# Recurrent token mixing, convolution and spatial gating, then a routed expert layer

A Trainium2 kernel in raw Bass, and a series of changes to it. Each change is traced through the code, then its result is given.

The kernel projects 512 tokens of width 1024 on the tensor engine, with weight tiles in a four-slot ring and results alternating between the two `proj` banks, and feeds a convolution, a spatial gate and four head pairs of a chunked recurrence. A layer norm, a sigmoid router and index tables follow. The last part runs 32 + `more` expert passes of 64 token slots each: pool gathers half-rows into `xe`, pe transposes them and multiplies by the expert weights, act applies Silu and the gate, dve adds the kept rows and normalises `x2`, and pool scatters the result. The statistics of a pass cross partition halves through a small pe product into `pair`, which pe issues one pass later. Counting semaphores order everything; `s_base`, `s_stat`, `s_ye` and `s_yp` begin with one extra count.

## The inputs

The reference program's inputs, by name, type and shape:

~~~text
x: float32 [1, 512, 1024]
w_in_first: float32 [1024, 5792]
w_in_rest: float32 [0, 1024, 5824]
rwkv_mu: float32 [1, 1696]
rwkv_mu_vres: float32 [0, 32]
rwkv_w0: float32 [1, 512]
rwkv_w_up: float32 [1, 32, 512]
rwkv_a0: float32 [1, 512]
rwkv_a_up: float32 [1, 32, 512]
rwkv_g_up: float32 [1, 96, 512]
rwkv_v0: float32 [0, 512]
rwkv_v_up: float32 [0, 32, 512]
rwkv_k_k: float32 [1, 512]
rwkv_k_a: float32 [1, 512]
rwkv_r_k: float32 [1, 8, 64]
rwkv_gn_g: float32 [1, 512]
rwkv_gn_b: float32 [1, 512]
rwkv_w_o: float32 [1, 512, 1024]
sgu_ln_g: float32 [1, 256]
sgu_ln_b: float32 [1, 256]
sgu_w: float32 [1, 4, 128, 128]
sgu_b: float32 [1, 4, 128]
sgu_w_o: float32 [1, 256, 1024]
conv_dw: float32 [1, 31, 256]
conv_db: float32 [1, 256]
conv_ln_g: float32 [1, 256]
conv_ln_b: float32 [1, 256]
conv_w_o: float32 [1, 256, 1024]
w_out: float32 [1, 1024, 1024]
ln1_g: float32 [1, 1024]
ln1_b: float32 [1, 1024]
router_w: float32 [1024, 32]
router_b: float32 [32]
moe_w_gate: float32 [1, 32, 1024, 512]
moe_w_up: float32 [1, 32, 1024, 512]
moe_w_down: float32 [1, 32, 512, 1024]
ln2_g: float32 [1, 1024]
ln2_b: float32 [1, 1024]
~~~

## The kernel

This version passes the check below. Parts that the changes do not touch are left out, as marked.

~~~python
from contextlib import ExitStack
import numpy as np
import concourse.bass as bass
from concourse import mybir
F32 = mybir.dt.float32
I32 = mybir.dt.int32
U32 = mybir.dt.uint32
ALU = mybir.AluOpType
ACT = mybir.ActivationFunctionType
AX_X = mybir.AxisListType.X
ADD, SUB, MUL, MAX = ALU.add, ALU.subtract, ALU.mult, ALU.max
P = 128
T, D = 512, 1024
KT = D // P
TT = T // P
HD = 64
RW = 512
HP = RW // P
LORA_W, LORA_A, LORA_G = 32, 32, 96
SGU = 256
CONV, TAPS = 256, 31
OFF_WL = 3 * RW
OFF_GL = OFF_WL + LORA_W + LORA_A
OFF_SGU = OFF_GL + LORA_G
OFF_CONV = OFF_SGU + 2 * SGU
OFF_GATE = OFF_CONV + 2 * CONV
ALPHA = 2 ** 0.25
LN_EPS, GN_EPS = 1e-5, 64e-5
DECAY_SCALE = float(np.exp(-0.5))
N_EXP, GROUPS, TOPK, FE = 32, 4, 2, 512
PER_GROUP = N_EXP // GROUPS
SLOTS = 64
MORE = T * TOPK // SLOTS - 1
PASSES = N_EXP + MORE + 1
GU = KT * 2 * FE
WD = FE // P * D
CHUNK = 2 * 2 * FE
NCH = (GU + WD) // CHUNK
BIG = 1e30
MU, W0, A0, KK_, KA_, RK_, GNG, GNB, CDB, CLG, CLB, CDW = 0, 14, 18, 22, 26, 30, 34, 38, 42, 44, 46, 48
N_PAR = CDW + 2 * TAPS
CONSTS = {}
# ... lines 43 to 72 left out
TABLE = constant_table()
FILL = {"prep": 13, "turned": 2, "scores": 5, "solve": 1, "chain": 1, "y": 3, "var": 0}
EARLY_FILL = {"v_norm": 8, "conv_sum": 8, "conv_sq": 4, "conv_norm": 12}
CHUNKS = T // HD
GATE_TILES, EARLY = 3 * D // P, 4
PAIR_GATES = (GATE_TILES - EARLY) // HP
FILL["var"] = PAIR_GATES * KT - sum(v * {"chain": CHUNKS - 1, "solve": 5}.get(k, 1) for k, v in FILL.items())
assert FILL["var"] >= 0 and sum(EARLY_FILL.values()) == EARLY * KT and (GATE_TILES - EARLY) % HP == 0
def column_tiles():
    tiles = [(OFF_CONV + P * i, P) for i in range(4)]
    tiles += [(OFF_SGU + SGU + P * i, P) for i in range(2)]
    tiles += [(OFF_SGU + P * i, P) for i in range(2)]
    tiles += [(OFF_WL, LORA_W + LORA_A), (OFF_GL, LORA_G)]
    tiles += [(OFF_GATE + P * g, P) for g in range(EARLY)]
    g = EARLY
    for hp in range(HP):
        tiles += [(RW * n + P * hp, P) for n in range(3)]
        tiles += [(OFF_GATE + P * (g + i), P) for i in range(PAIR_GATES)]
        g += PAIR_GATES
    return tiles
TILES = column_tiles()
RING = 4
V_TILES = (4, 5)
def phase_after(tile):
    if tile < 4:
        return tile + 1
    if tile < 6:
        return 8
    return tile + 3
class Gates:
    def __init__(self):
        self.done = 0
    def step(self, n):
        first = self.done
        self.done += n
        return range(first, self.done)
def phase_of_gate(g):
    if g < EARLY:
        return 12 + g
    pair, n = divmod(g - EARLY, PAIR_GATES)
    return 12 + EARLY + (3 + PAIR_GATES) * pair + 3 + n
def program(nc, x_tok, xT, w_in, par, table, lora, rows, sgu_b, sgu_wT, w_o, w_out, router_w, zeros, w_gu, w_down, out):
    with ExitStack() as ctx:
        def sb(name, shape, dt=F32):
            return ctx.enter_context(nc.sbuf_tensor(name, shape, dt))
        def sem(name):
            return ctx.enter_context(nc.semaphore(name))
# ... lines 120 to 130 left out
        ARENA = 23100
# ... lines 132 to 134 left out
        proj = ctx.enter_context(nc.psum_tensor("proj", [P, 2, T], F32))
        bank = ctx.enter_context(nc.psum_tensor("bank", [P, 6, T], F32))
        def C(name):
            at, n = CONSTS[name]
            return const[:, at:at + n]
        def par_col(c):
            return par_sb[:, c:c + 1]
        CLG_S, GNG_S, EPS_CONV, EPS_GN, MU_LATE = N_PAR, N_PAR + 2, N_PAR + 6, N_PAR + 7, N_PAR + 8
        WL, HALF = (slice(0, LORA_W + LORA_A), slice(P // 2, P // 2 + LORA_W + LORA_A)), T // 2
        class Cut:
            def __init__(self, base):
                self.at = base
            def __call__(self, n, **split):
                v = arena[:, self.at:self.at + n]
                self.at += n
                assert self.at <= ARENA, self.at
                return v.rearrange(split["r"], **split["k"]) if split else v
# ... lines 152 to 154 left out
        PADDED = T + TAPS - 1
# ... lines 156 to 177 left out
        KS, VS = (slice(0, HD), slice(HD, P)), (slice(HD, P), slice(0, HD))
        def per_chunk(n):
            return cut(8 * n, r="p (h j n) -> p h j n", k=dict(h=2, j=TT))
        X0, Y0, Y1 = (per_chunk(P) for _ in range(3))
        V, AK = (per_chunk(HD) for _ in range(2))
        BR, KR = (per_chunk(P) for _ in range(2))
        L16, L16T, LX, ZT = (per_chunk(HD) for _ in range(4))
        E, ET = (arena[:, at:at + T].rearrange("p (h j n) -> p h j n", h=2, j=TT) for at in (8 * T, 10 * T))
# ... lines 186 to 199 left out
        SETS = 4
# ... lines 201 to 225 left out
        def late(where, flat, n):
            at = place[where]
            place[where] += n
            return flat[:, at:at + n]
# ... lines 230 to 249 left out
        x1_dram = nc.dram_tensor("x1_rows", (T * 2, D // 2), F32).ap()
        y_dram = nc.dram_tensor("y_rows", (T * 2, D // 2), F32).ap()
# ... lines 252 to 330 left out
            def chunk_src(e, c):
                n = c * CHUNK
                return w_gu[e, :, n:n + CHUNK] if n < GU else w_down[e, :, n - GU:n - GU + CHUNK]
            def load(b, c, e):
                sp.dma_start(w_chunk[b][c], chunk_src(e, c)).then_inc(s_w[b][c], 16)
# ... lines 336 to 365 left out
            def reload(e, b, used):
                for c in range(NCH):
                    sp.wait_ge(s_used, used + c + 2)
                    n = c * CHUNK
                    src = w_gu[bass.ds(e, 1), :, n:n + CHUNK] if n < GU else w_down[bass.ds(e, 1), :, n - GU:n - GU + CHUNK]
                    sp.dma_start(w_chunk[b][c], src.rearrange("a p n -> (a p) n")).then_inc(s_w[b][c], 16)
# ... lines 372 to 375 left out
        def _(pool):
# ... lines 377 to 422 left out
            def gather(p):
                pool.tensor_copy(idx_now[:, 0:1], idx_tab[:, bass.ds(p, 1)]).then_inc(s_idx, 1)
                pool.wait_ge(s_idx, p + 1)
                pool.sem_inc(s_begun, 1)
                pool.indirect_dma_start(xe, None, x1_dram, bass.IndirectOffsetOnAxis(ap=idx_now[:, 0:1], axis=0),
                                        bounds_check=last_half_row, oob_is_err=False).then_inc(s_xe, 16)
            def next_tokens(p):
                pool.wait_ge(s_xe, p * 16 + 16)
                pool.wait_ge(s_xeTp, p + 1)
                pool.wait_ge(s_xnow, p + 1)
                gather(p + 1)
            def lower_rows(p, first=False):
                pool.tensor_copy(up_now[:, 0:1], up_tab[:, bass.ds(p, 1)]).then_inc(s_up, 1)
                pool.wait_ge(s_up, p + 1)
                if not first:
                    pool.wait_ge(s_yst, p * 16)
                pool.sem_inc(s_begun, 1)
                pool.indirect_dma_start(y_low, None, y_dram, bass.IndirectOffsetOnAxis(ap=up_now[:, 0:1], axis=0),
                                        bounds_check=last_half_row, oob_is_err=False).then_inc(s_ylow, 16)
            def scatter_lower(p):
                pool.tensor_copy(low_now[:, 0:1], low_tab[:, bass.ds(p, 1)]).then_inc(s_low, 1)
                pool.wait_ge(s_low, p + 1)
                pool.wait_ge(s_ye, p + 2)
                pool.sem_inc(s_begun, 1)
                pool.indirect_dma_start(y_dram, bass.IndirectOffsetOnAxis(ap=low_now[:, 0:1], axis=0), y_e, None,
                                        bounds_check=last_half_row, oob_is_err=False).then_inc(s_yst, 16)
            def scatter_out(p, first=False):
                if not first:
                    pool.wait_ge(s_ost, p * 16)
                pool.tensor_copy(out_now[:, 0:1], up_tab[:, bass.ds(p, 1)]).then_inc(s_outidx, 1)
                pool.wait_ge(s_outidx, p + 1)
                pool.wait_ge(s_x2, p + 1)
                pool.sem_inc(s_begun, 1)
                pool.indirect_dma_start(out_dram, bass.IndirectOffsetOnAxis(ap=out_now[:, 0:1], axis=0), x2, None,
                                        bounds_check=last_half_row, oob_is_err=False).then_inc(s_ost, 16)
            def one_pass(p, first=False):
                next_tokens(p + 1)
                scatter_lower(p)
                scatter_out(p, first)
                pool.wait_ge(s_ylow, p * 16 + 16)
                lower_rows(p + 1)
            gather(0)
            pool.wait_ge(s_more, 1)
            pool.memset(y_low, 0.0).then_inc(s_xe0, 1)
            next_tokens(0)
            pool.wait_ge(s_xe0, 2)
            pool.wait_ge(s_y0, 16 * (T // SLOTS))
            lower_rows(0, first=True)
            one_pass(0, first=True)
            with pool.Fori(1, N_EXP - 1) as i:
                one_pass(i)
            more = pool.value_load(more_i[0:1, 0:1], min_val=0, max_val=MORE)
            with pool.If(more > 0):
                with pool.Fori(0, more) as i:
                    one_pass(i + (N_EXP - 1))
            scatter_out(more + (N_EXP - 1))
            pool.wait_ge(s_ost, more * 16 + 16 * N_EXP)
            pool.wait_ge(s_yst, more * 16 + 16 * (N_EXP - 1))
            pool.wait_ge(s_ylow, more * 16 + 16 * N_EXP)
            pool.wait_ge(s_xe, more * 16 + 16 * (N_EXP + 1))
        @block.scalar
        def _(act):
# ... lines 485 to 487 left out
            def take(out, func, rows_=P, **kw):
                ph = state_["phase"]
                act.wait_ge(s_proj, ph + 1)
                n = SGU if 4 <= ph < 8 else T
                act.activation(out, proj[0:rows_, ph % 2, 0:n], func, **kw).then_inc(s_projfree, 1)
                state_["phase"] += 1
            def take_raw(rows_=P):
                n = state_["raw"]
                if n == 0:
                    act.wait_ge(s_pads, 2)
                if n >= 2:
                    act.wait_ge(s_rawfree, n - 1)
                ph = state_["phase"]
                act.wait_ge(s_proj, ph + 1)
                act.activation(raw[0:rows_, n % 2, 1:T + 1], proj[0:rows_, ph % 2, :], ACT.Copy).then_inc(s_projfree, 1)
                state_["phase"] += 1
                state_["raw"] += 1
# ... lines 505 to 521 left out
            def evac_gates(n):
                for mm in gate.step(n):
                    if mm % KT == KT - 1:
                        g = mm // KT
                        assert state_["phase"] == phase_of_gate(g)
                        take(gates[:, g, :], ACT.Sigmoid)
            act.wait_ge(s_vstat, 1)
            act.activation(sgu_rs, sgu_rs, ACT.Sqrt).then_inc(s_vroot, 1)
            evac_gates(EARLY_FILL["v_norm"])
            act.wait_ge(s_lora, 2)
# ... lines 532 to 539 left out
            act.wait_ge(s_convvar, 1)
            act.activation(conv_rs, bank[:, 1, :], ACT.Sqrt, bias=par_col(EPS_CONV)).then_inc(s_convroot, 1)
            for i in range(2):
                act.wait_ge(s_convn, i + 1)
                act.wait_ge(s_scaled, 1)
                act.activation(conv_out[:, i, :], conv_sq[:, i, :], ACT.Silu, bias=par_col(CLB + i),
                               scale=par_col(CLG_S + i)).then_inc(s_convout, 1)
            evac_gates(EARLY_FILL["conv_norm"])
            act.wait_ge(s_early, 1)
            for hp in range(HP):
                take_raw()
                take_raw()
                act.wait_ge(s_z, hp + 1)
                act.activation(decay.rearrange("p (i t) -> p i t", i=2), bank[:, 0:2, 0:HALF], ACT.Sigmoid, bias=par_col(W0 + hp)).then_inc(s_decay, 1)
                act.activation(iclr.rearrange("p (i t) -> p i t", i=2), bank[:, 4:6, 0:HALF], ACT.Sigmoid, bias=par_col(A0 + hp)).then_inc(s_iclr, 1)
                act.wait_ge(s_cumlog, hp + 1)
                act.activation(cum, inv, ACT.Exp, scale=-DECAY_SCALE)
                act.activation(inv, inv, ACT.Exp, scale=DECAY_SCALE).then_inc(s_cum, 1)
                take_raw()
                act.wait_ge(s_ss, hp + 1)
                act.activation(norm, bank[:, 2, :], ACT.Sqrt).then_inc(s_norm, 1)
                evac_gates(FILL["prep"])
                act.wait_ge(s_tr, 4 * hp + 1)
# ... lines 563 to 570 left out
                def out(stage, *copies):
                    for g in range(2):
                        act.wait_ge(s_dm, 22 * hp + 2 * (stage - 1) + g + 1)
                        for dst, b in copies:
                            d = dst(g)
                            n = d.shape[-1]
                            ins = act.activation(d, bank[:, 3 * g + b, 0:TT * n].rearrange("p (j n) -> p j n", j=TT), ACT.Copy)
                        ins.then_inc(s_da, 1)
# ... lines 579 to 594 left out
                evac_gates(FILL["y"])
                act.wait_ge(s_var, hp + 1)
                act.activation(yrs, bank[:, 1, :], ACT.Sqrt, bias=par_col(EPS_GN)).then_inc(s_yroot, 1)
                evac_gates(FILL["var"])
            for c in range(TT + 1):
                if c < TT:
                    act.wait_ge(s_lnvar, c + 1)
                    act.activation(ln_rs[:, c:c + 1], ln_rs[:, c:c + 1], ACT.Sqrt).then_inc(s_lnroot, 1)
                if c:
                    act.wait_ge(s_x1Tp, c)
                    b = 2 * ((c - 1) % 2)
                    act.activation(x1T[:, (c - 1) % 2, :, :], bank[:, b:b + 2, :].rearrange("p b (k t) -> p (b k) t", k=4), ACT.Copy).then_inc(s_x1T, 1)
                    act.dma_start(x1_dram.rearrange("(t h) d -> t (h d)", h=2)[(c - 1) * P:c * P, :], x1[:, c - 1, :]).then_inc(s_x1st, 16)
            act.wait_ge(s_scp, 1)
            act.activation(scores[:, :, :], bank[:, 4, 0:TT * N_EXP].rearrange("p (c e) -> p c e", c=TT), ACT.Sigmoid).then_inc(s_score, 1)
            def keep_rows(p, n):
                act.wait_ge(s_xe, p * 16 + 16)
                act.activation(x_now[n], xe, ACT.Copy, scale=ALPHA).then_inc(s_xnow, 1)
            def one_pass(p, n, first=False):
                act.activation(warm[:, 1:2], warm[:, 0:1], ACT.Silu)
                act.wait_ge(s_hp, p + 1)
                act.activation(h_e, bank[:, 0, 0:FE // 2], ACT.Silu).then_inc(s_silu, 1)
                act.wait_ge(s_base, p + (2 if n is None else 1))
                keep_rows(p + 1, 0 if n is None else 1 - n)
                if first:
                    act.wait_ge(s_gains, 1)
                else:
                    act.wait_ge(s_yst, p * 16)
                    act.wait_ge(s_sum, p)
                act.wait_ge(s_yp, p + 2)
                act.activation(y_e, bank[:, 1, :], ACT.Copy, scale=gate_tab[:, bass.ds(p, 1)]).then_inc(s_ye, 1)
                act.activation(warm[:, 2:3], warm[:, 0:1], ACT.Sqrt)
                act.wait_ge(s_dev, p + 1)
                act.activation(half_rs[:, 2:3], pair[:, 1:2], ACT.Sqrt, bias=half_rs[:, 1:2], scale=0.5).then_inc(s_root, 1)
            act.wait_ge(s_more, 1)
            act.sem_inc(s_ye, 1)
            keep_rows(0, 0)
            one_pass(0, 0, first=True)
            one_pass(1, 1)
            with act.Fori(1, N_EXP // 2) as i:
                for n in range(2):
                    one_pass(act.snap(i * 2 + n, min_val=2, max_val=N_EXP - 1), n)
            more = act.value_load(more_i[0:1, 0:1], min_val=0, max_val=MORE)
            with act.If(more > 0):
                with act.Fori(0, more) as i:
                    one_pass(i + N_EXP, None)
        @block.vector
        def _(dve):
            seq = {"n": 0, "raw": 0}
            def then(ins):
                seq["n"] += 1
                ins.then_inc(s_dve, 1)
                dve.wait_ge(s_dve, seq["n"])
            dve.wait_ge(s_par, 32)
            dve.tensor_scalar(par_sb[:, CLG_S:CLG_S + 2], par_sb[:, CLG:CLG + 2], CONV ** 0.5, None, MUL)
            dve.memset(par_sb[:, EPS_CONV:EPS_CONV + 1], CONV * LN_EPS)
            dve.memset(par_sb[:, EPS_GN:EPS_GN + 1], HD * GN_EPS)
            dve.tensor_scalar(par_sb[:, GNG_S:GNG_S + 4], par_sb[:, GNG:GNG + 4], HD ** 0.5, None, MUL).then_inc(s_scaled, 1)
            dve.wait_ge(s_scaled, 1)
            dve.wait_ge(s_projfree, 4)
            dve.wait_ge(s_pads, 2)
            for i in range(2):
                dve.tensor_tensor(conv_in[:, i, TAPS - 1:PADDED], conv_val[:, i, :], conv_gate[:, i, :], MUL).then_inc(s_convin, 1)
            dve.wait_ge(s_convin, 2)
            for tap in range(TAPS):
                for i in range(2):
# ... lines 661 to 667 left out
                    ins.then_inc(s_convacc, 1)
            def shift(dst, mu, rows_=P, done=None):
                n = seq["raw"]
                seq["raw"] += 1
                ph = 10 + n if n < 2 else 12 + EARLY + (3 + PAIR_GATES) * ((n - 2) // 3) + (n - 2) % 3
                dve.wait_ge(s_projfree, ph + 1)
                now, before = raw[0:rows_, n % 2, 1:T + 1], raw[0:rows_, n % 2, 0:T]
                then(dve.tensor_tensor(dst, before, now, SUB))
                dve.scalar_tensor_tensor(dst, dst, par_sb[0:rows_, MU + mu:MU + mu + 1], now, MUL, ADD).then_inc(s_rawfree, 1)
# ... lines 677 to 682 left out
            then(ins)
            dve.tensor_scalar(sgu_rs, sgu_mv[:, :, 1], LN_EPS, None, ADD).then_inc(s_vstat, 1)
            dve.wait_ge(s_vroot, 1)
            then(dve.reciprocal(sgu_rs, sgu_rs))
# ... lines 687 to 729 left out
            for hp in range(HP):
                shift(r_, 0 + hp)
                shift(k_, 4 + hp)
                dve.wait_ge(s_rawfree, 2 + 3 * hp + 2)
                then(dve.tensor_scalar(kk, k_, par_col(KK_ + hp), None, MUL))
                dve.tensor_tensor(sq, kk, kk, MUL).then_inc(s_sq, 1)
                dve.wait_ge(s_decay, hp + 1)
# ... lines 737 to 742 left out
                dve.wait_ge(s_norm, hp + 1)
                then(dve.tensor_scalar(norm, norm, 1e-12, None, MAX))
                then(dve.reciprocal(norm, norm))
                dve.wait_ge(s_cum, hp + 1)
# ... lines 747 to 765 left out
                def mask(name, n=P):
                    at = CONSTS[name][0]
                    return const[:, at:at + n].unsqueeze(1).broadcast_to([P, 2 * TT, n])
                def both(t):
                    return t.rearrange("p h j n -> p (h j) n")
# ... lines 771 to 783 left out
                def stage(n, f):
                    for g in range(2):
                        dve.wait_ge(s_dm, 22 * hp + 2 * (n - 1) + g + 1)
                        f(g, lambda b, n=P: bank[:, 3 * g + b, 0:TT * n].rearrange("p (j n) -> p j n", j=TT)).then_inc(s_dd, 1)
                def grow(g, b):
                    return dve.tensor_tensor(ZT[:, g], ZT[:, g], b(2, HD), ADD)
# ... lines 790 to 795 left out
                def once(g, b):
                    dve.tensor_copy(ET[:, g], b(2, HD))
                    return dve.tensor_tensor(L16[:, g], b(2, HD), mask("ident_twice", HD)[:, 0:TT, :], ADD)
# ... lines 799 to 802 left out
                def maps(n, g, dst, own):
                    src = bank[:, 3 * g + 1:3 * g + 3, :].rearrange("p c (j w n) -> p w j c n", j=TT, w=2)[:, n]
                    return dve.tensor_tensor(dst[:, g].rearrange("p j (c n) -> p j c n", c=2), src, own.rearrange("p (j c n) -> p j c n", j=TT, c=2), ADD)
# ... lines 806 to 831 left out
            for c in range(TT):
# ... lines 833 to 841 left out
                then(dve.bn_aggr(ln_mv[:, c, :], ln_stat[:, c, :]))
                dve.tensor_scalar(ln_rs[:, c:c + 1], ln_mv[:, c, 1:2], LN_EPS, None, ADD).then_inc(s_lnvar, 1)
                dve.wait_ge(s_lnroot, c + 1)
                then(dve.reciprocal(ln_rs[:, c:c + 1], ln_rs[:, c:c + 1]))
# ... lines 846 to 849 left out
                dve.tensor_tensor(x1[:, c, :], x1[:, c, :], ln_rows[:, 1, :], ADD).then_inc(s_x1, 1)
            def bc(name, shape, n=None):
                v = C(name) if n is None else C(name)[:, 0:n]
                return v.unsqueeze(1).broadcast_to([P, shape, n or CONSTS[name][1]])
            NG = TT * GROUPS
            dve.memset(warm, 0.0)
            dve.memset(chosen[:, 0, :], 0.0)
            dve.wait_ge(s_score, 1)
# ... lines 858 to 873 left out
            GATE_, RANK, QUOT, BASE, PASS_, LEFT, TMP, ROW = range(2, 10)
# ... lines 875 to 885 left out
            KC = TOPK * TT
# ... lines 887 to 893 left out
            def picked(dst, row):
                then(dve.tensor_tensor(work, hot_f, row, MUL))
                then(dve.tensor_reduce(small[:, dst, :], work, AX_X, ADD))
# ... lines 897 to 912 left out
            EXTRA, INCL, FIRST, ZERO = range(4)
            NM = T // SLOTS - 1
# ... lines 915 to 929 left out
            def over_passes(v):
                return v.unsqueeze(2).broadcast_to([P, KC, PASSES])
# ... lines 932 to 940 left out
            dve.tensor_copy(gate_tab[:, :], tab[:, 2, :])
            dve.tensor_scalar(half_rs[:, 0:1], C("half"), 4.0 * T, None, ADD)
            dve.tensor_scalar(idx_tab[:, :], tab[:, 0, :], C("half"), 4.0 * T, ADD, ADD).then_inc(s_tab, 1)
            dve.tensor_scalar(up_tab[:, :], tab[:, 1, :], C("half"), 4.0 * T, ADD, ADD)
            lower = chosen[:, :, :].rearrange("p c e -> p (c e)")[:, 0:PASSES]
            then(dve.tensor_copy(lower, tab[:, 1, :]))
            then(dve.tensor_tensor(lower, tab[:, 0, :], lower, SUB))
            then(dve.tensor_scalar(low_tab[:, :], lower, half_rs[:, 0:1], None, ADD))
            dve.tensor_copy(more_i[:, :], count[:, INCL, N_EXP - 1:N_EXP]).then_inc(s_more, 1)
            dve.wait_ge(s_more, 1)
            def products(p):
                dve.wait_ge(s_hp, p + 1)
                dve.wait_ge(s_silu, p + 1)
                dve.tensor_tensor(h_e, h_e, bank[:, 0, FE // 2:FE], MUL).then_inc(s_h, 1)
                turned(p + 1)
                dve.wait_ge(s_hTp, p + 1)
                dve.tensor_copy(hT, bank[:, 3, 0:FE // 2].rearrange("p (c s) -> p c s", c=2)).then_inc(s_hT, 1)
            half_mv = ln_mv[:, 0, :]
            mean, dev_in, root = half_rs[:, 0:1], half_rs[:, 1:2], half_rs[:, 2:3]
            def finish(p, n, first=False):
                dve.wait_ge(s_xnow, p + 1)
                dve.wait_ge(s_ylow, p * 16 + 16)
                if not first:
                    dve.wait_ge(s_ost, p * 16)
                dve.tensor_tensor(x2, x_now[n], y_low, ADD).then_inc(s_base, 1)
                dve.wait_ge(s_base, p + 2)
                dve.wait_ge(s_ye, p + 2)
                dve.tensor_tensor(x2, x2, y_e, ADD).then_inc(s_sum, 1)
                dve.wait_ge(s_sum, p + 1)
                dve.bn_stats(ln_stat[:, 0, 0:6], x2).then_inc(s_norm2, 1)
                dve.wait_ge(s_norm2, p * 4 + 1)
                dve.memset(half_rs[:, 3:4], 0.0)
                dve.bn_aggr(half_mv, ln_stat[:, 0, 0:6]).then_inc(s_stat, 1)
                dve.wait_ge(s_pair, p + 2)
                dve.tensor_scalar(mean, pair[:, 0:1], 0.5, None, MUL)
                dve.scalar_tensor_tensor(dev_in, pair[:, 0:1], -0.5, half_mv[:, 0:1], MUL, ADD).then_inc(s_norm2, 1)
                dve.wait_ge(s_norm2, p * 4 + 2)
                dve.tensor_scalar(dev_in, dev_in, dev_in, LN_EPS, MUL, ADD).then_inc(s_dev, 1)
                dve.scalar_tensor_tensor(x2, x2, mean, ln2_g, SUB, MUL).then_inc(s_norm2, 1)
                dve.wait_ge(s_root, p + 1)
                dve.reciprocal(root, root).then_inc(s_norm2, 1)
                dve.wait_ge(s_norm2, p * 4 + 4)
                dve.scalar_tensor_tensor(x2, x2, root, ln2_b, MUL, ADD).then_inc(s_x2, 1)
            def turned(p):
                dve.wait_ge(s_xeTp, p + 1)
                dve.tensor_copy(xeT, bank[:, 2, :].rearrange("p (c s) -> p c s", c=4)).then_inc(s_xeT, 1)
            turned(0)
            dve.sem_inc(s_base, 1)
            dve.sem_inc(s_stat, 1)
            products(0)
            dve.wait_ge(s_lnback, 64)
            dve.tensor_copy(ln2_g, y_e)
            dve.tensor_copy(ln2_b, x2).then_inc(s_gains, 1)
            dve.wait_ge(s_gains, 1)
            finish(0, 0, first=True)
            products(1)
            finish(1, 1)
            with dve.Fori(1, N_EXP // 2) as i:
                for n in range(2):
                    p = dve.snap(i * 2 + n, min_val=2, max_val=N_EXP - 1)
                    products(p)
                    finish(p, n)
            more = dve.value_load(more_i[0:1, 0:1], min_val=0, max_val=MORE)
            with dve.If(more > 0):
                with dve.Fori(0, more) as i:
                    products(i + N_EXP)
                    finish(i + N_EXP, 0)
        @block.tensor
        def _(pe):
            st = {"phase": 0, "tile": 0}
            def open_phase():
                ph = st["phase"]
                st["phase"] += 1
                if ph >= 2:
                    pe.wait_ge(s_projfree, ph - 1)
                return ph % 2
            def tile_in():
                n = st["tile"]
                st["tile"] += 1
                pe.wait_ge(s_win[n % RING], 16 * (n // RING + (n % RING >= 2)))
                return n % RING
            def channels(w=P):
                slot, b = tile_in(), open_phase()
                for k in range(KT):
                    ins = pe.matmul(proj[0:w, b, :], ring[:, slot, k, 0:w], xT_sb[:, k, :], start=(k == 0), stop=(k == KT - 1))
                ins.then_inc(s_proj, 1)
# ... lines 1027 to 1055 left out
            def fill(n):
                for mm in gate.step(n):
                    k = mm % KT
                    if k == 0:
                        gate_at["slot"], gate_at["bank"] = tile_in(), open_phase()
                    ins = pe.matmul(proj[:, gate_at["bank"], :], ring[:, gate_at["slot"], k, :], xT_sb[:, k, :],
                                    start=(k == 0), stop=(k == KT - 1))
                    if k == KT - 1:
                        ins.then_inc(s_proj, 1)
# ... lines 1065 to 1073 left out
            for i in range(2):
                for c in range(TT):
                    for at in range(2):
                        g = 2 * i + at
                        ins = pe.matmul(bank[HD * at:HD * at + HD, 2 + i, c * P:(c + 1) * P], sgu_v[:, c, g * HD:(g + 1) * HD],
                                        sgu_w[:, g, :], start=True, stop=True)
            ins.then_inc(s_mix, 1)
            fill(EARLY_FILL["conv_sq"])
# ... lines 1082 to 1086 left out
            for hp in range(HP):
# ... lines 1088 to 1097 left out
                for at, half in enumerate(WL):
                    for b, up in enumerate((slice(half.start, half.start + LORA_W), slice(half.start + LORA_W, half.stop))):
                        ins = pe.matmul(bank[:, 4 * b + at, 0:HALF], lora_sb[up, 0, ch], wl_al[up, 0:HALF], start=True, stop=True)
                ins.then_inc(s_z, 1)
                channels()
                pe.wait_ge(s_sq, hp + 1)
                pe.matmul(bank[:, 2, :], C("head_ones"), sq, start=True, stop=True).then_inc(s_ss, 1)
                pe.wait_ge(s_pr, hp + 1)
                pe.matmul(bank[:, 3, :], C("head_ones"), kkn, start=True, stop=True).then_inc(s_bs, 1)
                fill(FILL["prep"])
                pe.wait_ge(s_ch, hp + 1)
                for b, src in ((2, ar[:, 0, :]), (5, v_), (3, bH), (4, kH)):
                    for j in range(TT):
                        part = src[:, j * P:(j + 1) * P]
                        if b == 5:
                            ins = pe.matmul(bank[:, b, j * P:(j + 1) * P], part, C("centre"), start=True, stop=True)
                        else:
                            ins = pe.transpose(bank[:, b, j * P:(j + 1) * P], part, C("ident"))
# ... lines 1116 to 1120 left out
                for j in range(TT):
                    for banks, lhs in (((0, 1), bT), ((2, 5), kT)):
                        for h, c in quarters:
                            t = slice(j * P + HD * c, j * P + HD * c + HD)
                            pe.matmul(bank[HD * c:HD * c + HD, banks[h], j * P:(j + 1) * P], lhs[KS[h], t],
                                      ar[KS[h], 0:2 + h:1 + h, t], start=True, stop=True)
                    for h, c in quarters:
                        t = slice(j * P + HD * c, j * P + HD * c + HD)
                        ins = pe.matmul(bank[HD * c:HD * c + HD, 3 + h, j * P:j * P + HD], ar[KS[h], 0, t], bT[KS[h], t], start=True, stop=True)
                ins.then_inc(s_sc, 1)
                fill(FILL["scores"])
                def stage(acts, dves, products, more=0):
                    for g in range(2):
                        if acts:
# ... lines 1135 to 1143 left out
                    fill(more)
                more = FILL["solve"]
                pe.wait_ge(s_scev, 3 * hp + 1)
                stage(0, 0, lambda g: [(0, L16T[:, g], L16[:, g]), (1, L16[:, g], L16T[:, g])])
                pe.wait_ge(s_scev, 3 * hp + 3)
                stage(1, 1, lambda g: [(0, ET[:, g], E[:, g]), (2, E[:, g], ZT[:, g])])
                for g in range(2):
                    pe.wait_ge(s_da, 16 * hp + 2 + g + 1)
                    pe.wait_ge(s_dd, 14 * hp + 2 + g + 1)
                    for j in range(TT):
                        for c in range(2):
                            t = slice(HD * c, HD * c + HD)
                            pe.matmul(bank[t, 3 * g + 1, j * HD:j * HD + HD], AK[t, g, j, :], V[t, g, j, :], start=True, stop=True)
                    for j in range(TT):
                        for t in KS:
                            ins = pe.matmul(bank[t, 3 * g + 2, j * HD:j * HD + HD], L16[t, g, j, :], ZT[t, g, j, :], start=True, stop=True)
                    ins.then_inc(s_dm, 1)
                fill(more)
                stage(3, 3, lambda g: [(0, L16[:, g], ZT[:, g])], more)
                stage(4, 0, lambda g: [(2, L16[:, g], E[:, g])], more)
                stage(0, 4, lambda g: [(2, LX[:, g], ZT[:, g]), (1, ZT[:, g], LX[:, g])])
                stage(0, 0, lambda g: [(0, ZT[:, g], X0[:, g])])
                stage(5, 5, lambda g: [(1, ET[:, g], E[:, g])], more)
                stage(7, 0, lambda g: [(2, L16T[:, g], L16[:, g])], more)
                stage(6, 6, lambda g: [(0, L16[:, g], Y0[:, g])])
                for g in range(2):
                    pe.wait_ge(s_da, 16 * hp + 14 + g + 1)
                    for j in range(TT):
                        at, t = slice(j * P, (j + 1) * P), [slice(HD * c, HD * c + HD) for c in range(2)]
                        for part in (KS[g], VS[g]):
                            for c in range(2):
                                pe.matmul(bank[part, 3 * g + 1 + c, at], Y1[t[c], g, j, part], BR[t[c], g, j, :], start=True, stop=part == KS[g])
                        for c in range(2):
                            ins = pe.matmul(bank[VS[g], 3 * g + 1 + c, at], V[t[c], g, j, :], KR[t[c], g, j, :], start=False, stop=True)
                    ins.then_inc(s_dm, 1)
                pe.wait_ge(s_init, 4 * hp + 4)
                for c in range(CHUNKS - 1):
                    for h in range(2):
# ... lines 1182 to 1185 left out
                        pe.matmul(bank[KS[h], 0, HD * (c % 2):HD * (c % 2) + HD], gh[:, h, c // 2, HD * (c % 2):HD * (c % 2) + HD],
                                  state[:, c, h, :], start=True, stop=True).then_inc(s_cm, 1)
                    fill(FILL["chain"])
                pe.wait_ge(s_ce, 2 * (CHUNKS - 1) * (hp + 1))
                pe.wait_ge(s_out2, 2 * hp + 2)
                for c in range(CHUNKS):
                    for h in range(2):
                        ins = pe.matmul(bank[HD * h:HD * h + HD, 3, HD * c:HD * c + HD], state[:, c, h, :],
                                        out2[:, h, c // 2, HD * (c % 2):HD * (c % 2) + HD], start=True, stop=True)
                ins.then_inc(s_ymm, 1)
                pe.matmul(bank[:, 5, :], lora_sb[0:LORA_G, 1, ch], gl[0:LORA_G, :], start=True, stop=True)
                fill(FILL["y"])
                pe.wait_ge(s_yc, hp + 1)
                pe.matmul(bank[:, 1, :], C("head_ones"), ysq, start=True, stop=True).then_inc(s_var, 1)
                fill(FILL["var"])
            for m in range(KT):
# ... lines 1202 to 1206 left out
                for n, src, k0, nk in parts:
                    if m == 0 and n == 0:
                        pe.wait_ge(s_out, HP)
                    for k in range(nk):
# ... lines 1211 to 1213 left out
            def mix(c):
                for i in range(2):
                    n = 2 * c + i
                    if n >= 2:
                        pe.wait_ge(s_pre, n - 1)
                    for k in range(KT):
                        if n == 0:
                            pe.wait_ge(s_merged, k + 1)
                        ins = pe.matmul(proj[:, n % 2, :], merged[:, k, c * P:(c + 1) * P], wout_sb[:, k, T * i:T * i + T],
                                        start=(k == 0), stop=(k == KT - 1))
                    ins.then_inc(s_mx, 1)
            def turn_x1(c):
                pe.wait_ge(s_x1, c + 1)
                if c >= 2:
                    pe.wait_ge(s_x1T, c - 1)
                for k in range(KT):
                    ins = pe.transpose(bank[:, 2 * (c % 2) + k // 4, P * (k % 4):P * (k % 4) + P], x1[:, c, k * P:(k + 1) * P], C("ident"))
                ins.then_inc(s_x1Tp, 1)
            def router(c):
                pe.wait_ge(s_x1T, c + 1)
                for k in range(KT):
                    ins = pe.matmul(bank[:, 4, c * N_EXP:(c + 1) * N_EXP], x1T[:, c % 2, k, :], rw_sb[:, k, :],
                                    start=(k == 0), stop=(k == KT - 1))
                if c == TT - 1:
                    ins.then_inc(s_scp, 1)
# ... lines 1239 to 1251 left out
            for n in range(TT + 1, 1, -1):
                pe.matmul(bank[:, 5, (TT + 1 - n) * N_EXP:(TT + 1) * N_EXP], C("ones"), chosen[:, 0:n, :], start=(n == TT + 1), stop=False)
            pe.matmul(bank[:, 5, 0:TT * N_EXP], C("earlier"), chosen[:, 1:, :], start=False, stop=True).then_inc(s_rank, 1)
            for n in range(TOPK * TT):
                if n % 2 == 0:
# ... lines 1257 to 1259 left out
                ins = pe.matmul(bank[:, 4, 0:3 * PASSES], slot_hot[:, n, :], pass_hot[:, n, :, :], start=(n == 0), stop=(n == TOPK * TT - 1))
            ins.then_inc(s_tabp, 1)
            pe.wait_ge(s_tab, 1)
            def turn(p):
                pe.wait_ge(s_xe, p * 16 + 16)
                pe.wait_ge(s_xeT, p)
                for c in range(4):
                    ins = pe.transpose(bank[:, 2, c * P:(c + 1) * P], xe[:, c * P:(c + 1) * P], C("ident"))
                ins.then_inc(s_xeTp, 1)
            def pair_stats(p):
                pe.wait_ge(s_stat, p + 1)
                for h in range(2):
                    ins = pe.matmul(pair[SLOTS * h:SLOTS * h + SLOTS, :], C("ident_twice"), ln_mv[:, 0, :], start=True, stop=True)
                ins.then_inc(s_pair, 1)
            def one_pass(p, b, loads, last):
                pe.wait_ge(s_xeT, p + 1)
                gu = [v.rearrange("p (k h n) -> p k h n", k=2, h=2) for v in w_chunk[b][0:4]]
                for k in range(KT):
                    if k == 4:
                        pair_stats(p)
                    if k % 2 == 0:
                        pe.wait_ge(s_w[b][k // 2], loads)
                    for h in range(2):
                        ins = pe.matmul(bank[SLOTS * h:SLOTS * h + SLOTS, 0, :], xeT[:, k % 4, SLOTS * (k // 4):SLOTS * (k // 4) + SLOTS],
                                        gu[k // 2][:, k % 2, h, :], start=(k == 0), stop=(k == KT - 1))
                    if k == KT - 1:
                        ins.then_inc(s_hp, 1)
                    elif k % 2 == 1 and last:
                        ins.then_inc(s_used, 1)
                turn(p + 1)
                pe.wait_ge(s_h, p + 1)
                for c in range(2):
                    ins = pe.transpose(bank[:, 3, c * P:(c + 1) * P], h_e[:, c * P:(c + 1) * P], C("ident"))
                ins.then_inc(s_hTp, 1)
                if last:
                    pe.sem_inc(s_used, 1)
                pe.wait_ge(s_hT, p + 1)
                pe.wait_ge(s_ye, p + 1)
                wd = [v.rearrange("p (f h n) -> p f h n", f=2, h=2) for v in w_chunk[b][4:6]]
                for f in range(4):
                    if f % 2 == 0:
                        pe.wait_ge(s_w[b][4 + f // 2], loads)
                    for h in range(2):
                        ins = pe.matmul(bank[SLOTS * h:SLOTS * h + SLOTS, 1, :], hT[:, f % 2, SLOTS * (f // 2):SLOTS * (f // 2) + SLOTS],
                                        wd[f // 2][:, f % 2, h, :], start=(f == 0), stop=(f == 3))
                    if f == 1 and last:
                        ins.then_inc(s_used, 1)
                ins.then_inc(s_yp, 1)
            turn(0)
            pe.wait_ge(s_first, 1)
            pe.sem_inc(s_yp, 1)
            def expert(e, b, loads):
                extra = pe.value_load(extra_i[0:1, bass.ds(e, 1)], min_val=0, max_val=MORE)
                first = pe.value_load(first_i[0:1, bass.ds(e, 1)], min_val=0, max_val=PASSES - 2)
                pe.wait_ge(s_yp, first + 1)
                pe.sem_inc(s_used, 1)
                with pe.If(extra > 0):
                    with pe.Fori(0, extra) as n:
                        one_pass(first + n, b, loads, False)
                one_pass(first + extra, b, loads, True)
            with pe.Fori(0, N_EXP // SETS) as i:
                for b in range(SETS):
                    expert(pe.snap(i * SETS + b, min_val=0, max_val=N_EXP - 1), b, i * 16 + 16)
            pe.wait_ge(s_more, 1)
            more = pe.value_load(more_i[0:1, 0:1], min_val=0, max_val=MORE)
            pair_stats(more + N_EXP)
def tiles_of(v):
    return v.reshape(-1, P).T
def kernel(**inputs):
# ... lines 1329 to 1345 left out
    arrays = {
# ... lines 1347 to 1351 left out
        "lora": lora,
        "rows": np.concatenate([a[n].reshape(-1) for n in ("sgu_ln_g", "sgu_ln_b", "ln1_g", "ln1_b", "ln2_g", "ln2_b", "router_b")])[None],
        "sgu_b": a["sgu_b"][0],
        "sgu_wT": a["sgu_w"][0].transpose(2, 0, 1),
# ... lines 1356 to 1362 left out
    }
    nc = bacc.Bacc("TRN2", target_bir_lowering=False, num_devices=1)
    aps = []
    for name, v in arrays.items():
        arrays[name] = v = np.ascontiguousarray(v)
        aps.append(nc.dram_tensor(name, v.shape, mybir.dt.from_np(v.dtype), kind="ExternalInput").ap())
    out = nc.dram_tensor("out", (T, D), F32, kind="ExternalOutput").ap()
# ... lines 1370 to 1373 left out
~~~

## The check

Each version is built for the chip and then run in the instruction-level simulator with its race detector on. The run must end, and the outputs must be finite and agree with the reference within bounds. A version can fail by a data race (a PSUM bank conflict among them), a semaphore race, a deadlock, NaN or inf, wrong values, a read of memory that it has not written, or a refusal by the build. The simulator fills memory that was never written with NaN and refuses most reads of bytes that still belong to an earlier tile.

## Change 1, to the kernel above

This one passes the check and is taken as given; a later change starts from it.

~~~diff
--- before.py
+++ after.py
@@ -610,6 +610,11 @@
             def keep_rows(p, n):
                 act.wait_ge(s_xe, p * 16 + 16)
                 act.activation(x_now[n], xe, ACT.Copy, scale=ALPHA).then_inc(s_xnow, 1)
+            def deviation(p, early=False):
+                if not early:
+                    act.activation(warm[:, 2:3], warm[:, 0:1], ACT.Sqrt)
+                act.wait_ge(s_dev, p + 1)
+                act.activation(half_rs[:, 2:3], pair[:, 1:2], ACT.Sqrt, bias=half_rs[:, 1:2], scale=0.5).then_inc(s_root, 1)
             def one_pass(p, n, first=False):
                 act.activation(warm[:, 1:2], warm[:, 0:1], ACT.Silu)
                 act.wait_ge(s_hp, p + 1)
~~~

## Change 2, to the kernel above

~~~diff
--- before.py
+++ after.py
@@ -1275,8 +1275,6 @@
                 pe.wait_ge(s_xeT, p + 1)
                 gu = [v.rearrange("p (k h n) -> p k h n", k=2, h=2) for v in w_chunk[b][0:4]]
                 for k in range(KT):
-                    if k == 4:
-                        pair_stats(p)
                     if k % 2 == 0:
                         pe.wait_ge(s_w[b][k // 2], loads)
                     for h in range(2):
@@ -1287,6 +1285,7 @@
                     elif k % 2 == 1 and last:
                         ins.then_inc(s_used, 1)
                 turn(p + 1)
+                pair_stats(p)
                 pe.wait_ge(s_h, p + 1)
                 for c in range(2):
                     ins = pe.transpose(bank[:, 3, c * P:(c + 1) * P], h_e[:, c * P:(c + 1) * P], C("ident"))
~~~

The change moves pair_stats(p) in the pe one_pass from the middle of the gate-and-up matmuls to just after turn(p + 1). Two things are to be checked: whether the waits of turn(p + 1) on s_xe and s_xeT can be met before pair_stats(p) raises s_pair, and whether s_pair reaches the count finish(p - 1) awaits without needing the s_h that products(p) raises afterwards.

For p >= 1, `turn(p + 1)` needs `gather(p + 1)`, which pool issues in `next_tokens(p)` at the head of its `one_pass(p - 1)` or, for p = 0, earlier still. That gather waits for `s_xeTp` at p + 1, from `turn(p)` in pe's preceding pass, and for `s_xnow` at p + 1, from `keep_rows(p)`. Act runs `keep_rows(p)` before the `s_dev` wait of the same pass, and it needs `s_base` at p + 1 or less, which the first add of `finish(p - 1)` supplies above its `s_pair` wait. `s_xeT` at p + 1 comes from `turned(p)` in `products(p - 1)`. For p >= 2, pool's `one_pass(p - 2)` before it needs `s_x2` at p - 1 from `finish(p - 2)`, which rests on `pair_stats(p - 1)`. None of these needs `pair_stats(p)`.

`finish(p - 1)` awaits `s_pair` at p + 1, and calls 0 to p of `pair_stats` give exactly p + 1. The call's own wait, `pe.wait_ge(s_stat, p + 1)`, is met by dve's opening increment plus p calls of `finish`, each counting at `bn_aggr` ahead of its `s_pair` wait. The call stands above `pe.wait_ge(s_h, p + 1)`, so `products(p)` is not required, and every wait is met.

Verdict: it passes the check.

Result: the version passed the check.

## Change 3, on top of change 1

~~~diff
--- before.py
+++ after.py
@@ -458,9 +458,10 @@
             def one_pass(p, first=False):
                 next_tokens(p + 1)
                 scatter_lower(p)
+                pool.wait_ge(s_ylow, p * 16 + 16)
+                pool.wait_ge(s_base, p + 2)
+                lower_rows(p + 1)
                 scatter_out(p, first)
-                pool.wait_ge(s_ylow, p * 16 + 16)
-                lower_rows(p + 1)
             gather(0)
             pool.wait_ge(s_more, 1)
             pool.memset(y_low, 0.0).then_inc(s_xe0, 1)
@@ -643,6 +644,7 @@
             with act.If(more > 0):
                 with act.Fori(0, more) as i:
                     one_pass(i + N_EXP, None)
+            deviation(more + (N_EXP - 1))
         @block.vector
         def _(dve):
             seq = {"n": 0, "raw": 0}
@@ -976,6 +978,7 @@
                 dve.wait_ge(s_norm2, p * 4 + 1)
                 dve.memset(half_rs[:, 3:4], 0.0)
                 dve.bn_aggr(half_mv, ln_stat[:, 0, 0:6]).then_inc(s_stat, 1)
+            def normed(p):
                 dve.wait_ge(s_pair, p + 2)
                 dve.tensor_scalar(mean, pair[:, 0:1], 0.5, None, MUL)
                 dve.scalar_tensor_tensor(dev_in, pair[:, 0:1], -0.5, half_mv[:, 0:1], MUL, ADD).then_inc(s_norm2, 1)
@@ -1009,7 +1012,9 @@
             with dve.If(more > 0):
                 with dve.Fori(0, more) as i:
                     products(i + N_EXP)
+                    normed(i + (N_EXP - 1))
                     finish(i + N_EXP, 0)
+            normed(more + (N_EXP - 1))
         @block.tensor
         def _(pe):
             st = {"phase": 0, "tile": 0}
~~~

The change splits normed out of finish, calls it in the extra-pass loop and at the end, adds a closing deviation, and moves lower_rows(p + 1) before scatter_out(p). Two things are to be checked: whether every finish has a normed that raises s_dev to the count act's one_pass awaits, and whether the closing deviation leaves one s_root increment per pass.

`finish(p)` now ends at `bn_aggr`, and the lines that raise `s_dev` and `s_x2` lie in `normed`. Dve calls `products(0)`, `finish(0)`, `products(1)`, `finish(1)` and the 30 passes of its `Fori` with no `normed` among them. Only the extra loop and the closing line call it: more + 1 calls against more + 32 of `finish`. Act's `one_pass` still has `act.wait_ge(s_dev, p + 1)` ahead of its last instruction.

In `one_pass(0)` act raises `s_silu` to 1, writes `y_e`, and stops with `s_dev` at 0 where 1 is needed. Dve completes `finish(0)` and enters `products(1)`, where it waits for `s_silu` at 2. That second Silu stands in act's `one_pass(1)`, behind the `s_dev` wait, and dve's first `normed` stands behind `products(1)`. The circle is closed.

At the second place, more + 32 passes raise `s_root` once each and the closing `deviation` adds another, one too many. The program never gets that far, since act never leaves `one_pass(0)`. The program deadlocks.

Verdict: it deadlocks.

Result: the version deadlocked.

~~~text
DeadlockException: Deadlock detected!
simulate(): machine quiescent with 16 timeline(s) still parked — deadlock:
  Core 0: DVE waits for ACT, ACT waits for DVE.
  The program has branches, so an instruction said to be still to come may never run.
  Core 0: DVE is stuck at I-2276 (TensorTensor, kernel.py:961): silu_ready (Sem234) is 1 and must be >= 2. ACT I-1128 (Activation, k
~~~

## Change 4, to the kernel above

~~~diff
--- before.py
+++ after.py
@@ -458,9 +458,10 @@
             def one_pass(p, first=False):
                 next_tokens(p + 1)
                 scatter_lower(p)
+                pool.wait_ge(s_ylow, p * 16 + 16)
+                pool.wait_ge(s_base, p + 2)
+                lower_rows(p + 1)
                 scatter_out(p, first)
-                pool.wait_ge(s_ylow, p * 16 + 16)
-                lower_rows(p + 1)
             gather(0)
             pool.wait_ge(s_more, 1)
             pool.memset(y_low, 0.0).then_inc(s_xe0, 1)
~~~

The change makes pool's one_pass wait on s_ylow and s_base and issue lower_rows(p + 1) before scatter_out(p) instead of after it. Two things are to be checked: whether s_base can reach p + 2 while scatter_out(p) is still unissued, and whether that count guarantees that finish(p) has read y_low before the gather of lower_rows(p + 1) overwrites it.

`s_base` reaches p + 2 at the first add of `finish(p)`. That add waits for `s_xnow` at p + 1, from `keep_rows(p)` (in act's `one_pass(p - 1)` for p >= 1); for `s_ylow` at p * 16 + 16, from `lower_rows(p)`; and, for p >= 1, for `s_ost` at p * 16, from `scatter_out(p - 1)`. Pool has issued both of those before its `one_pass(p)` begins. On dve the add follows `products(p)` and the whole of `finish(p - 1)`, whose `s_pair` count p + 1 comes from `pair_stats(p)` in the middle of pe's `one_pass(p)`. Nothing here needs `scatter_out(p)`, so pool's new wait is met.

Dve opens with `dve.sem_inc(s_base, 1)` and each `finish` adds one, so p + 2 is exactly the count of `finish(p)`. The increment is attached to `dve.tensor_tensor(x2, x_now[n], y_low, ADD)`, the instruction that reads `y_low`. The `s_ylow` wait shows that the previous gather has landed, which frees `up_now` as well, and `lower_rows(p + 1)` still waits for `s_yst` at (p + 1) * 16. The overwrite follows the read.

Verdict: it passes the check.

Result: the version passed the check.
